# A change to a kernel

A Trainium2 kernel in raw Bass. Each change is traced through the code before it is run; then its result is given, and at the end why.

## The inputs

From the reference program:

~~~python
D_MODEL = 1024
BATCH = 1
SEQ = 256
DEPTH = 2
GRID_W = 64
CTX_LEN = 256
N_MOD = 9
SC_WIDTH = 512
SC_KSIZE = 3
ML_HEADS = 4
ML_DQK = 128
ML_DV = 256
ML_CHUNK = 64
ML_QK_W = ML_HEADS * ML_DQK
ML_V_W = ML_HEADS * ML_DV
DA_HEADS = 4
DA_HALF = 64
DA_DV = 2 * DA_HALF
DA_QK_W = DA_HEADS * 2 * DA_HALF
DA_V_W = DA_HEADS * DA_DV
Q_BLOCK = 128
ROPE_BASE = 10000.0
FFN_HIDDEN = 2816
ALPHA = (2 * DEPTH) ** 0.25
BETA = (8 * DEPTH) ** -0.25
LN_EPS = 1e-5
kernel_name = 'hybrid_conv_mlstm_diffattn_prefix_block'
_drawn_inputs = setup_inputs
def setup_inputs(seed: int = 0) -> dict:
    key = jax.random.key(seed)
    ks = iter(jax.random.split(key, 32))
    def nrm(shape, s):
        return jax.random.normal(next(ks), shape, jnp.float32) * s
    n_in = sum(mixer_split_sizes())
    f_off = 3 * SC_WIDTH + 2 * ML_QK_W + 2 * ML_V_W + 2 * ML_HEADS
    forget_bias = jnp.tile(jnp.linspace(3.0, 6.0, ML_HEADS, dtype=jnp.float32), 2)
    return {
        'x': nrm((BATCH, SEQ, D_MODEL), 1.0),
        'c': nrm((BATCH, D_MODEL), 1.0),
        'ctx': nrm((BATCH, CTX_LEN, D_MODEL), 1.0),
        'c_ctx': nrm((D_MODEL,), 1.0),
        'w_ada': nrm((DEPTH, D_MODEL, N_MOD * D_MODEL), 0.5 * D_MODEL ** -0.5),
        'b_ada': nrm((DEPTH, N_MOD * D_MODEL), 0.02),
        'ln_g': 1.0 + nrm((DEPTH, 3, D_MODEL), 0.02),
        'ln_b': nrm((DEPTH, 3, D_MODEL), 0.02),
        'ffn1_up': nrm((DEPTH, D_MODEL, 2 * FFN_HIDDEN), D_MODEL ** -0.5),
        'ffn1_down': nrm((DEPTH, FFN_HIDDEN, D_MODEL), BETA * FFN_HIDDEN ** -0.5),
        'ffn2_up': nrm((DEPTH, D_MODEL, 2 * FFN_HIDDEN), D_MODEL ** -0.5),
        'ffn2_down': nrm((DEPTH, FFN_HIDDEN, D_MODEL), BETA * FFN_HIDDEN ** -0.5),
        'w_in': nrm((DEPTH, D_MODEL, n_in), D_MODEL ** -0.5),
        'b_in': nrm((DEPTH, n_in), 0.02).at[:, f_off:f_off + 2 * ML_HEADS].add(forget_bias),
        'conv_w': nrm((DEPTH, SC_KSIZE, SC_WIDTH), SC_KSIZE ** -0.5),
        'w_sc': nrm((DEPTH, SC_WIDTH, D_MODEL), BETA * SC_WIDTH ** -0.5),
        'w_ml': nrm((DEPTH, ML_V_W, D_MODEL), BETA * ML_V_W ** -0.5),
        'w_da': nrm((DEPTH, DA_V_W, D_MODEL), BETA * DA_V_W ** -0.5),
        'w_o': nrm((DEPTH, D_MODEL, D_MODEL), BETA * D_MODEL ** -0.5),
        'lam_q1': nrm((DEPTH, DA_HALF), 0.1),
        'lam_k1': nrm((DEPTH, DA_HALF), 0.1),
        'lam_q2': nrm((DEPTH, DA_HALF), 0.1),
        'lam_k2': nrm((DEPTH, DA_HALF), 0.1),
        'da_norm_g': 1.0 + nrm((DEPTH, DA_DV), 0.02),
    }
def setup_inputs(seed=0):
    import zlib
    import numpy as np
    out = dict(_drawn_inputs(seed))
    spreads = {}
    factors = {'lam_q1': 3.371, 'lam_k1': 8.0, 'lam_q2': 8.0, 'lam_k2': 8.0, 'da_norm_g': 45.346}
    for name, (base, spread) in spreads.items():
        noise = np.random.default_rng([zlib.crc32(name.encode()), seed]).standard_normal(out[name].shape)
        drawn = base * np.exp(spread * noise) if base else spread * noise
        out[name] = jnp.asarray(drawn.astype(out[name].dtype))
    for name, factor in factors.items():
        out[name] = (out[name] * factor).astype(out[name].dtype)
    return out
~~~

## The kernel

This version passes the check below. Parts that the changes do not touch are left out, as marked.

~~~python
import math
import numpy as np
import concourse.bass as bass
from concourse import mybir
F32 = mybir.dt.float32
F32R = mybir.dt.float32r
ACT = mybir.ActivationFunctionType
ALU = mybir.AluOpType
AXX = mybir.AxisListType.X
P = 128
D = 1024
KD = D // P
SEG = 256
TOK = 2 * SEG
TT = TOK // P
DEPTH = 2
FH = 2816
KF = FH // P
# ... lines 19 to 23 left out
DA_HALF = 64
# ... lines 25 to 28 left out
DOWN_K = [range(0, 6), range(6, 12), range(12, 17), range(17, 22)]
LAST_K = [range(0, 6), range(6, 12), range(12, 18), range(18, 22)]
RAW = 2
RAW_LATE = 4
SPLIT = 4
CH_UP, CH_DOWN, CH_PROJ, CH_WO = 2 * KF, 4 * KD, 48, KD
BLOCK = 4 * P
# ... lines 36 to 39 left out
UP_BODIES, DOWN_BODIES = KF // 2, KD // 2
ADA_UP = UP_BODIES - 2
# ... lines 42 to 44 left out
ADA_STEP = {0: 0, 1: 1, 2: 2, 4: 3}
assert ADA_OF[1, "up0"] + ADA_UP == ADA_OF[1, "down0"] == DEPTH * ADA_BLOCKS - ADA_DOWN[1]
NORMS = 3 * DEPTH
LAG = (0, 0, 2, 4)
STAGE_SPLITS = [(b, j) for b in range(4) for j in range(4 if b < 2 else 3)]
# ... lines 50 to 55 stand in the diff
def is_wo(n):
    return n % 3 == 2
def seg_order(n):
    if n >= 5:
        return [LAT]
    return [LAT, CTX] if n == 4 else [CTX, LAT]
def pivot_tiles(n):
    return 3 if is_wo(n) else 6
# ... lines 64 to 70 left out
def centre_index(n, k):
    return CENTRED_WO.index(k) if is_wo(n) else k
def before(n, count, first=1):
# ... lines 74 to 82 left out
def segs_before(n):
    return before(n, lambda m: len(seg_order(m)))
# ... lines 85 to 88 left out
def u_count(n, order, k):
    return items_before(n, 0) + len(ITEM) * order + ITEM_OF[k] + 1
def xn_count(n, order, k):
    return items_before(n, 1) + len(ITEM) * order + ITEM_OF[k] + 1
# ... lines 93 to 142 left out
    for step in order:
        if step[0] in EVAC_ENGINE:
# ... lines 145 to 194 left out
    for layer in range(DEPTH):
# ... lines 196 to 203 left out
BASES, CHUNKS = bases()
# ... lines 205 to 210 left out
def raw_place(base, c, i=0, step=0):
# ... lines 212 to 219 left out
    before = LATE // RAW - 1 if slot < RAW else 0
# ... lines 221 to 234 left out
def build(nc, x, c, ctx, c_ctx, w_ada, b_ada, ln_g, ln_b, ffn1_up, ffn1_down, ffn2_up, ffn2_down,
# ... lines 236 to 238 left out
    def at(name, shape, dtype, offset=None):
        size = int(np.prod(shape[1:])) * 4
        if offset is None:
            offset = spot[0]
            spot[0] += (size + 31) // 32 * 32
        return nc.alloc_sbuf_tensor_at(name, shape, dtype, offset=offset)
    h = at("h", [P, KD, TOK], F32)
    u_at = spot[0]
    u_hi = at("u_hi", [P, KD, TOK], F32R)
    u_lo = at("u_lo", [P, KD, TOK], F32R)
# ... lines 249 to 261 left out
    mod_a = at("mod_a", [P, KD, 2], F32)
    mod_b = at("mod_b", [P, KD, 2], F32)
# ... lines 264 to 266 left out
    neg_lam = at("neg_lam", [P, DEPTH], F32)
    lam_e = at("lam_e", [P, DEPTH, 2], F32)
    gate_bias = at("gate_bias", [P, DEPTH], F32)
    small = at("small", [P, 16], F32)
# ... lines 271 to 276 stand in the diff
    assert spot[0] <= 229368, spot[0]
    KB = 1024
    ada_acc = [scr[4][:, :], ada_acc1[:, :]]
    ada_in_up = at("ada_in_up", [P, 2, 2 * BLOCK], F32, region + 88 * KB)
    ada_in_down = at("ada_in_down", [P, 2, 2 * BLOCK], F32, region + 96 * KB)
    g_hi = at("g_hi", [P, KF, TOK], F32R, region)
    g_lo = at("g_lo", [P, KF, TOK], F32R, region + KF * TOK * 4)
# ... lines 284 to 344 left out
        return isinstance(r, int) and r in APART
# ... lines 346 to 348 left out
    def split_views(r, slot, raw_slot, kn):
# ... lines 350 to 354 left out
        else:
            own, seg = apart_rows(r)
# ... lines 357 to 359 left out
    def weight_tiles(r, slot, k):
        own = slice(k * P, (k + 1) * P)
# ... lines 362 to 365 left out
        rows_of, seg = apart_rows(r)
        own = slice(seg.start + k % 2 * P, seg.start + (k % 2 + 1) * P)
# ... lines 368 to 376 left out
    ps = [nc.alloc_psum_tensor(f"ps{i}", [P, 512], F32) for i in range(8)]
    mean_of, spread_of = (ps[6], ps[4]), (ps[7], ps[5])
    LAST_DOWN = (4, 5)
    def sem(name):
        return nc.alloc_semaphore(name)
    const_in, x_landed, rows_in, lam_landed, gate_in, wg_landed = (
        sem(n) for n in ("const_in", "x_landed", "rows_in", "lam_landed", "gate_in", "wg_landed"))
# ... lines 384 to 387 left out
        sem(n) for n in ("cs_split", "stage_hi_done", "stage_lo_done", "stage_used"))
    zeroed = sem("zeroed")
    rows_turned, cols_ready, cs_ready, lam_dot, lam_exp = (
        sem(n) for n in ("rows_turned", "cols_ready", "cs_ready", "lam_dot", "lam_exp"))
    x_turned, hi_done, lo_done, chunk_used, evac_act, evac_dve = (
        sem(n) for n in ("x_turned", "hi_done", "lo_done", "chunk_used", "evac_act", "evac_dve"))
    ada_copied, ada_done, ada_ev, g_hi_done, g_ready, sum_done = (
        sem(n) for n in ("ada_copied", "ada_done", "ada_ev", "g_hi_done", "g_ready", "sum_done"))
    ada_in = [sem(f"ada_in{i}") for i in range(2)]
    ada_mul, ada_turned, ada_totalled = (sem(n) for n in ("ada_mul", "ada_turned", "ada_totalled"))
    ln_pivot, ln_pivot_out, ln_cent, ln_sq, ln_added, ln_rest = (
        sem(n) for n in ("ln_pivot", "ln_pivot_out", "ln_cent", "ln_sq", "ln_added", "ln_rest"))
    ln_cols, ln_mean, ln_var, ln_std, ln_inverse, ln_spread, ln_xn, half_done = (
        sem(n) for n in ("ln_cols", "ln_mean", "ln_var", "ln_std", "ln_inverse", "ln_spread", "ln_xn", "half_done"))
    cols_mod, u_hi_done, u_ready, h_ready = (sem(n) for n in ("cols_mod", "u_hi_done", "u_ready", "h_ready"))
    yf_ready, y_hi_done, y_ready = (sem(n) for n in ("yf_ready", "y_hi_done", "y_ready"))
    v_turned, v_placed, rot_done, rope_done = (sem(n) for n in ("v_turned", "v_placed", "rot_done", "rope_done"))
    wg_ready, mg_done, gate_act, gate_dve, gate_turn = (
        sem(n) for n in ("wg_ready", "mg_done", "gate_act", "gate_dve", "gate_turn"))
    ng_ready, s_ready, e_ready, pw_ready = (sem(n) for n in ("ng_ready", "s_ready", "e_ready", "pw_ready"))
    num_ready, hsum_ready, h_turned, ht_ready = (sem(n) for n in ("num_ready", "hsum_ready", "h_turned", "ht_ready"))
    sc_ready, smax_ready, p_ready, wgt_ready, wgt_turned, wt_ready, o_ready, o_copied, o_sq = (
        sem(n) for n in ("sc_ready", "smax_ready", "p_ready", "wgt_ready", "wgt_turned", "wt_ready",
                         "o_ready", "o_copied", "o_sq"))
    o_std, o_scaled, o_turned, yda_f, yda_h, yda_ready = (
        sem(n) for n in ("o_std", "o_scaled", "o_turned", "yda_f", "yda_h", "yda_ready"))
    ada_summed = sem("ada_summed")
    z_part, z_sum, z_hi_done, z_ready = (sem(n) for n in ("z_part", "z_sum", "z_hi_done", "z_ready"))
# ... lines 416 to 421 stand in the diff
        if isinstance(value, int) and value <= 0:
            return
        eng.wait_ge(s, value)
    def halves(t0):
        return [(0, slice(0, SEG)), (1, slice(SEG, TOK))] if t0 == 0 else [(1, slice(SEG, TOK))]
    def t0_of(layer, x_only=True):
        return SEG if layer == DEPTH - 1 and x_only else 0
# ... lines 429 to 431 left out
        layer, i = (n - 1) // 3, (n - 1) % 3
# ... lines 433 to 440 left out
    def branch_done(n, k, order):
        layer, i = (n - 1) // 3, (n - 1) % 3
        return BASES[layer, ("down0", "wo", "down1")[i]][2] + branch_index(n, k, order) + 1
# ... lines 444 to 465 left out
    def proj_done(layer, n):
        kind, i = NTH_PROJ[n]
        _, _, a, d = PLANS[layer][kind, i]
        _, a0, d0 = BASES[layer, "proj"]
# ... lines 470 to 473 left out
    def gate_free(layer, n):
        if n < 4:
            return proj_done(layer, CH_PROJ - 4 + n)
        step = GATE_CHUNKS[layer][n - 4]
        _, a0, d0 = BASES[layer, "gate"]
# ... lines 479 to 483 left out
    for layer in range(DEPTH):
# ... lines 485 to 592 left out
        for layer in range(DEPTH):
# ... lines 594 to 605 left out
    def _(pe):
# ... lines 607 to 627 left out
        for b in range(4):
            for j in range(4):
# ... lines 630 to 634 left out
                for e in range(2):
                    k, own = 2 * j + e, slice(e * BLOCK, (e + 1) * BLOCK)
# ... lines 637 to 661 left out
        def chunk(r, slot, bank, parts, cols_of, first=True, last=True, ready=None, signal=chunk_used,
                  after_k=None, then=None):
            pe.wait_ge(lo_done, r + 1)
            for n, (a_hi, a_lo) in enumerate(parts):
                wh, wl = weight_tiles(r, slot, n)
                a, b = first and n == 0, last and n == len(parts) - 1
                if ready is not None:
                    pe.wait_ge(ready[0], ready[1] + n)
                pe.matmul(ps[bank][:, cols_of], wh, a_hi, start=a, stop=False)
                pe.matmul(ps[bank][:, cols_of], wh, a_lo, start=False, stop=False)
                m = pe.matmul(ps[bank][:, cols_of], wl, a_hi, start=False, stop=b)
                if n == len(parts) - 1:
                    m.then_inc(signal, 1)
                if n == after_k:
                    then()
        def of(hi, lo, ks, cols_of):
            return [(hi[:, k, cols_of], lo[:, k, cols_of]) for k in ks]
        def pivot(n):
            pe.wait_ge(sum_done, sums_before(n) + pivot_tiles(n))
            t = slice(norm_t0(n), TOK)
            pe.matmul(ps[6][:, t], mean_w, scr[5][:, t], start=True, stop=True).then_inc(ln_pivot, 1)
        def halves_of(seg):
            return [slice(seg.start + t * P, seg.start + (t + 1) * P) for t in range(2)]
        def statistics(n, order):
            _, seg = seg_order(n)[order]
            one = mean_w[:, 0:1]
            pe.wait_ge(ln_rest, segs_before(n) + order + 1)
            for t, tok in enumerate(halves_of(seg)):
                pe.matmul(spread_of[order][:, t:t + 1], scr[5][:, tok], one, start=True, stop=True)
            pe.wait_ge(ln_added, added_before(n) + branch_index(n, KD - 1, order))
            for t, tok in enumerate(halves_of(seg)):
                m = pe.matmul(spread_of[order][:, 2 + t:3 + t], scr[2][:, tok], one, start=True, stop=True)
            m.then_inc(ln_cols, 1)
            pe.matmul(mean_of[order][:, seg], mean_w, scr[5][:, seg], start=True, stop=True).then_inc(ln_mean, 1)
        def spread(n, order):
            _, seg = seg_order(n)[order]
            pe.wait_ge(ln_inverse, segs_before(n) + order + 1)
            for t, tok in enumerate(halves_of(seg)):
                m = pe.matmul(spread_of[order][:, tok], stat[:, order, 6 + t:7 + t].to_broadcast([P, P]), ident,
# ... lines 701 to 706 stand in the diff
                for q in range(4):
                    nth = step - LAG[q]
                    if not 0 <= nth < len(items):
                        continue
                    order, seg, k = items[nth]
                    if nth == 0:
                        pe.wait_ge(lo_done, base + q + 1)
                        if n and is_wo(n):
                            pe.wait_ge(evac_dve, branch_done(n, 4 + q, len(orders) - 1))
# ... lines 716 to 724 stand in the diff
                    if step == STATS_AFTER + is_wo(n):
# ... lines 726 to 731 stand in the diff
            block = ADA_OF.get((layer, f"up{f}"))
            begin = ADA_BEGIN.get((layer, f"up{f}"))
            if n == 0:
# ... lines 735 to 740 stand in the diff
                    chunk(base + q + 4 * i, (base + q) % SPLIT, q, of(u_hi, u_lo, range(KD), t), t)
                    if q == 0 and block is not None and (not isinstance(i, int) or begin <= i < begin + ADA_UP):
                        ada_columns(block - begin + i)
            if n == 0:
# ... lines 745 to 747 left out
            with pe.Fori(3, UP_BODIES - 1) as i:
                body(i)
            body(UP_BODIES - 1)
        def down(layer, f):
            base, a0, d0 = BASES[layer, f"down{f}"]
            t = slice(t0_of(layer) if f else 0, TOK)
            n = 3 * layer + 2 * f + 1
            pe.wait_ge(evac_act, a0 - 1)
            pe.wait_ge(evac_dve, d0 - 1)
            block = ADA_OF.get((layer, f"down{f}"))
            def part(q, i, cols_of, signal=chunk_used, bank=None, after_k=None, then=None):
                r = base + q + 8 * i
                ks = (LAST_K if is_apart(r) else DOWN_K)[q % 4]
# ... lines 761 to 800 left out
        def proj(layer, step):
            r, n, _, _ = PLANS[layer][step]
            base, a0, d0 = BASES[layer, "proj"]
# ... lines 804 to 942 left out
        def mixer(layer):
# ... lines 944 to 962 left out
            base, a0, d0 = BASES[layer, "wo"]
# ... lines 964 to 972 left out
            if len(segs) == 2:
                for e in range(4):
                    pe.wait_ge(evac_dve, d0 + 1 + e)
                    part(e, 1, segs[0][1], half_done)
                for e in range(4):
                    pe.wait_ge(evac_dve, branch_done(n, 4 + e, 0))
                    if e == 0:
                        part(e, 1, segs[1][1], after_k=5, then=lambda: statistics(n, 0))
                    elif e == 1:
                        part(e, 1, segs[1][1], after_k=3, then=lambda: spread(n, 0))
                    else:
                        part(e, 1, segs[1][1])
            else:
# ... lines 986 to 993 stand in the diff
            mixer(layer)
            up(layer, 1, 3 * layer + 2)
            down(layer, 1)
        for q in range(2):
            pe.wait_ge(h_ready, KD * 6 + 4 * (q + 1))
            for s in range(2):
                n = 2 * q + s
                for k in range(4):
                    m = pe.transpose(ps[n][:, k * P:(k + 1) * P], h[:, 4 * q + k, SEG + s * P:SEG + (s + 1) * P], ident)
                m.then_inc(out_turned, 1)
    @block.scalar
    def _(act):
        chain = [0]
        def link(ins):
            chain[0] += 1
            ins.then_inc(act_chain, 1)
            act.wait_ge(act_chain, chain[0])
        def silu_table():
            act.activation(small[:, 15:16], small[:, 0:1], ACT.Silu)
        def split(r, slot, place, kn=KD):
            wait(act, chunk_used, split_room(r))
# ... lines 1015 to 1018 left out
        def ahead(base, c, i=0, step=0, kn=KD):
            r = base + c + SPLIT
            if isinstance(i, int) and r + step * i >= CHUNKS:
                return
            split(r + step * i, r % SPLIT, raw_place(base, c + SPLIT, i, step), kn)
# ... lines 1024 to 1043 left out
        act.activation(cs[:, :, 1], cols[:, 3, 68:76], ACT.Silu).then_inc(cs_ready, 1)
# ... lines 1045 to 1052 left out
        def modulate(n, order, ks):
            s, seg = seg_order(n)[order]
            for k in ks:
                if k == 0 and order == 0:
                    act.wait_ge(cols_mod, n + 1)
                item, done = ITEM_OF[k], u_count(n, order, 0) - 1
                if n:
                    act.wait_ge(ln_xn, xn_count(n, order, k))
                if item >= 3:
                    act.wait_ge(u_ready, done + item - 1)
                elif order:
                    act.wait_ge(u_ready, done - 1 if item < 2 else done)
                act.activation(u32_of(n, k), h[:, k, seg], ACT.Identity, scale=mod_a[:, k, s:s + 1],
                               bias=mod_b[:, k, s:s + 1])
                m = act.activation(u_hi[:, k, seg], h[:, k, seg], ACT.Identity, scale=mod_a[:, k, s:s + 1],
# ... lines 1068 to 1073 stand in the diff
                act.activation(h[:, k, t], h[:, k, t], ACT.Identity, scale=res_g[:, k:k + 1],
                               bias=res_b[:, k:k + 1]).then_inc(h_ready, 1)
        def squares(n, ks, order=0):
            for k in ks:
                own = branch_index(n, k, order)
                if k < pivot_tiles(n):
                    act.wait_ge(ln_cent, KD * (n - 1) + centre_index(n, k) + 1)
                else:
                    act.wait_ge(evac_dve, branch_done(n, k, order))
                if k < full_tiles(n):
                    t, dst = slice(norm_t0(n), TOK), scr[2] if k == 0 else scr[k % 2]
                    earlier = k - 2
                else:
                    t, dst = seg_order(n)[order][1], scr[1]
                    earlier = own - 1
                if k and earlier > 0:
                    act.wait_ge(ln_added, added_before(n) + earlier)
                act.activation(dst[:, t], h[:, k, t], ACT.Square).then_inc(ln_sq, 1)
        def pivot_out(n):
            t = slice(norm_t0(n), TOK)
            act.wait_ge(ln_pivot, n)
            act.activation(scr[3][:, t], ps[6][:, t], ACT.Copy, scale=KD / pivot_tiles(n)).then_inc(ln_pivot_out, 1)
        def deviation(n, order):
            act.wait_ge(ln_var, segs_before(n) + order + 1)
            act.activation(stat[:, order, 4:6], stat[:, order, 2:4], ACT.Sqrt, bias=small[:, 0:1]).then_inc(ln_std, 1)
        def sqrt_table():
            act.activation(small[:, 15:16], small[:, 0:1], ACT.Sqrt)
        def up(layer, f):
            base, a0, d0 = BASES[layer, f"up{f}"]
            t0 = t0_of(layer) if f else 0
# ... lines 1104 to 1109 stand in the diff
                    act.wait_ge(chunk_used, base + q + 1 + 4 * i)
                    if q % 2 == 0:
                        act.wait_ge(evac_dve, d0 - 1 + 2 * i + q // 2)
                        act.activation(scr[q // 2][:, t0:TOK], ps[q][:, t0:TOK], ACT.Silu).then_inc(evac_act, 1)
                    else:
                        act.wait_ge(evac_dve, d0 + 1 + 2 * i + q // 2)
                        act.activation(g_hi[:, 2 * i + q // 2, t0:TOK], scr[2 + q // 2][:, t0:TOK], ACT.Copy
                                       ).then_inc(g_hi_done, 1)
                    if q == 2 and block is not None and (not isinstance(i, int) or begin <= i < begin + ADA_UP):
                        ada_totals(block - begin + i)
                    if isinstance(i, int) and i == 0:
# ... lines 1121 to 1126 left out
        def ada_totals(block):
            act.wait_ge(ada_turned, block - 3)
            wait(act, ada_ev, block)
            for s in range(2):
                for t in range(4):
                    own = ps[4 + s][:, t * P:(t + 1) * P]
# ... lines 1133 to 1187 left out
        def proj(layer, step):
            kind, i = step
            base, a0, d0 = BASES[layer, "proj"]
# ... lines 1191 to 1310 left out
        def gated_chunk(layer, step):
            kind, k = step
            base, a0, d0 = BASES[layer, "gate"]
            n, t0 = GATE_CHUNKS[layer].index(step), t0_of(layer)
            ahead(base, n, kn=(GATE_CHUNKS[layer] + [("gs", 0)] * 4)[n + SPLIT][0] in ("sc", "da") and 4 or KD)
            if kind in SIGMOIDS:
# ... lines 1317 to 1333 left out
                act.activation(gate_temp(step)[:, t0:TOK], ps[n % 4][:, t0:TOK], ACT.Tanh, scale=0.5,
                               bias=cols[:, ct, cc:cc + 1]).then_inc(evac_act, 1)
# ... lines 1336 to 1338 left out
        def mixer(layer):
# ... lines 1340 to 1364 left out
            base = BASES[layer, "wo"][0]
            n = 3 * layer + 2
            sqrt_table()
            for e in range(3):
                ahead(base, e, 0, 4)
            pivot_out(n)
            ahead(base, 3, 0, 4)
            squares(n, (0, 1, 2, 3))
            if len(seg_order(n)) == 2:
                squares(n, (4, 5, 6, 7), 0)
                deviation(n, 0)
                ahead(base, 0, 1, 4)
                squares(n, (4,), 1)
                modulate(n, 0, (0,))
                ahead(base, 1, 1, 4)
                squares(n, (5,), 1)
                modulate(n, 0, (1, 2))
                squares(n, (6,), 1)
                ahead(base, 2, 1, 4)
                modulate(n, 0, (3,))
                squares(n, (7,), 1)
                ahead(base, 3, 1, 4)
                modulate(n, 0, (4, 5))
                deviation(n, 1)
# ... lines 1389 to 1404 stand in the diff
        modulate(0, 0, (0, 1))
        split(2, 2, raw_place(2, 0))
        modulate(0, 0, (2, 3))
        split(3, 3, raw_place(3, 0))
        modulate(0, 0, (4, 5, 6, 7))
        modulate(0, 1, range(KD))
# ... lines 1411 to 1414 left out
        for layer in range(DEPTH):
# ... lines 1416 to 1419 left out
        for layer in range(DEPTH):
# ... lines 1421 to 1431 left out
    def _(pool):
        def late_sums(n):
            for order, (_, seg) in enumerate(seg_order(n)):
                for k in POOL_TILES:
                    own = branch_index(n, k, order)
                    pool.wait_ge(evac_dve, branch_done(n, k, order))
                    if k > POOL_TILES[0]:
                        pool.wait_ge(rest_added, rests_before(n) + len(POOL_TILES) * order + k - POOL_TILES[0])
                    a = h[:, k - 1, seg] if k == pivot_tiles(n) + 1 else scr[5][:, seg]
                    pool.tensor_tensor(scr[5][:, seg], a, h[:, k, seg], ALU.add).then_inc(rest_added, 1)
                    pool.wait_ge(ln_sq, squares_before(n) + own + 1)
                    pool.wait_ge(ln_added, added_before(n) + own - 1)
                    pool.tensor_tensor(scr[2][:, seg], scr[2][:, seg], scr[1][:, seg], ALU.add).then_inc(ln_added, 1)
        for layer in range(DEPTH):
            pool.wait_ge(chunk_used, BASES[layer, "down0"][0] + 4 * KD)
# ... lines 1447 to 1452 stand in the diff
        def link(ins):
            chain[0] += 1
            ins.then_inc(dve_chain, 1)
            dve.wait_ge(dve_chain, chain[0])
# ... lines 1457 to 1460 left out
        def after(value):
            dve.wait_ge(dve_chain, value)
        def split(r, slot, place, kn=KD):
            dve.wait_ge(hi_done, r + 1)
            wait(dve, chunk_used, split_room(r))
            hi, lo, whole = split_views(r, slot, place[0], kn)
            dve.tensor_tensor(lo, whole, hi.bitcast(F32), ALU.subtract).then_inc(lo_done, 1)
        def ahead(base, c, i=0, step=0, kn=KD):
            r = base + c + SPLIT
            if isinstance(i, int) and r + step * i >= CHUNKS:
                return
            split(r + step * i, r % SPLIT, raw_place(base, c + SPLIT, i, step), kn)
# ... lines 1473 to 1492 left out
        def ada_place(block, layer, total):
            first = 4 * block - layer * MODT
            m0 = 4 * block
            if isinstance(block, int):
                bias, dst = cols[:, layer, first:first + 4], mods[:, m0:m0 + 4, :]
            else:
                bias, dst = cols[:, layer, bass.ds(first, 4)], mods[:, bass.ds(m0, 4), :]
# ... lines 1500 to 1519 left out
        def halved_biases():
            dve.wait_ge(cols_ready, 4)
            for layer in range(DEPTH):
                for kind, n in (("mo", KD), ("gs", 3 * KD)):
                    ct, cc = bias_at(layer, SEC[kind])
                    own = cols[:, ct, cc:cc + n]
# ... lines 1526 to 1545 left out
        dve.engine_nop().then_inc(cols_mod, 1)
        def columns(n):
# ... lines 1548 to 1551 left out
            else:
                m0 = next_mods(n)
                shift, scale = mods[:, m0:m0 + KD, :], mods[:, m0 + KD:m0 + 2 * KD, :]
# ... lines 1555 to 1558 left out
                dve.tensor_scalar(res_g[:, :], g, ALPHA, None, ALU.mult)
                link(dve.tensor_scalar(res_b[:, :], b, ALPHA, None, ALU.mult))
            dve.engine_nop().then_inc(cols_mod, 1)
        def low_half(n, order, item):
            _, seg = seg_order(n)[order]
            ks = ITEM[item]
            k = slice(ks[0], ks[-1] + 1)
            dve.wait_ge(u_hi_done, u_count(n, order, ks[0]))
            if len(ks) == 1:
                whole = u32_of(n, ks[0]).unsqueeze(1)
# ... lines 1569 to 1574 stand in the diff
            t = slice(norm_t0(n), TOK)
            dve.wait_ge(ln_pivot_out, n)
            for k in ks:
                dve.tensor_tensor(h[:, k, t], h[:, k, t], scr[3][:, t], ALU.subtract).then_inc(ln_cent, 1)
        def add_squares(n, ks, order=0):
            for k in ks:
                own = branch_index(n, k, order)
                dve.wait_ge(ln_sq, squares_before(n) + own + 1)
                if own > 1:
                    dve.wait_ge(ln_added, added_before(n) + own - 1)
                t = slice(norm_t0(n), TOK) if k < full_tiles(n) else seg_order(n)[order][1]
                src = scr[k % 2] if k < full_tiles(n) else scr[1]
                dve.tensor_tensor(scr[2][:, t], scr[2][:, t], src[:, t], ALU.add).then_inc(ln_added, 1)
        def add_rest(n, k, order):
            _, seg = seg_order(n)[order]
            dve.wait_ge(evac_dve, branch_done(n, k, order))
# ... lines 1591 to 1605 left out
        def variance(n, order):
            dve.wait_ge(ln_cols, segs_before(n) + order + 1)
            own = stat[:, order, :]
            link(dve.tensor_copy(own[:, 0:4], spread_of[order][:, 0:4]))
            link(dve.tensor_tensor(own[:, 4:6], own[:, 0:2], own[:, 0:2], ALU.mult))
            dve.tensor_tensor(own[:, 2:4], own[:, 2:4], own[:, 4:6], ALU.subtract).then_inc(ln_var, 1)
        def inverse(n, order):
            dve.wait_ge(ln_std, segs_before(n) + order + 1)
            dve.reciprocal(stat[:, order, 6:8], stat[:, order, 4:6]).then_inc(ln_inverse, 1)
        def take_mean(n, order, k0, k1):
            _, seg = seg_order(n)[order]
            dve.wait_ge(ln_mean, segs_before(n) + order + 1)
            dve.wait_ge(evac_dve, branch_done(n, KD - 1, order))
            return mark(dve.tensor_tensor(h[:, k0:k1, seg], h[:, k0:k1, seg], over(mean_of[order][:, seg], k1 - k0),
                                          ALU.subtract))
        def scaled(n, order, item):
            _, seg = seg_order(n)[order]
            ks = ITEM[item]
            k = slice(ks[0], ks[-1] + 1)
            dve.wait_ge(ln_spread, segs_before(n) + order + 1)
            dve.tensor_tensor(h[:, k, seg], h[:, k, seg], over(spread_of[order][:, seg], len(ks)), ALU.mult
                              ).then_inc(ln_xn, 1)
        def without_mean(n, order):
            variance(n, order)
            inverse(n, order)
            first = take_mean(n, order, 0, 4)
            return first, take_mean(n, order, 4, KD)
        def all_items(n, order, taken, splits_of=None):
# ... lines 1634 to 1673 left out
        def up(layer, f):
            base, a0, d0 = BASES[layer, f"up{f}"]
            g0 = KF * (2 * layer + f)
# ... lines 1677 to 1679 left out
            def body(i):
                has, inner = block is not None, not isinstance(i, int)
                mac = has and (inner or begin - 1 <= i < begin - 1 + ADA_UP)
                add = has and (inner or begin <= i < begin + ADA_UP)
                mac = mac and (inner or i >= 1)
                for q in range(4):
# ... lines 1686 to 1690 left out
                    if q % 2:
                        dve.wait_ge(chunk_used, base + q + 1 + 4 * i)
                        dve.wait_ge(evac_act, a0 + e + 1 + 2 * i)
                        dve.tensor_tensor(scr[2 + e][:, t0:TOK], scr[e][:, t0:TOK], ps[q][:, t0:TOK], ALU.mult
                                          ).then_inc(evac_dve, 1)
                    if mac and not first:
                        ada_products(ada_in_up, block - begin + 1 + i, q)
                    if q % 2:
                        dve.wait_ge(g_hi_done, g0 + e + 1 + 2 * i)
                        dve.tensor_tensor(g_lo[:, 2 * i + e, t0:TOK], scr[2 + e][:, t0:TOK],
                                          g_hi[:, 2 * i + e, t0:TOK].bitcast(F32), ALU.subtract
# ... lines 1702 to 1707 stand in the diff
                lambdas()
            for i in range(1, PEELED):
                body(i)
            with dve.Fori(PEELED, UP_BODIES - 2) as i:
                body(i)
            body(UP_BODIES - 2)
            body(UP_BODIES - 1)
        def ada_products(stage2, block, j, es=range(2)):
# ... lines 1716 to 1719 left out
            for e in es:
                for s in range(2):
                    w, by = stage2[:, j % 2, e * BLOCK:(e + 1) * BLOCK], cs[:, 2 * j + e, s:s + 1]
                    if j == 0 and e == 0:
                        dve.tensor_scalar(ada_acc[s], w, by, None, ALU.mult).then_inc(ada_mul, 1)
# ... lines 1725 to 1728 left out
        def down(layer, f):
            base, _, d0 = BASES[layer, f"down{f}"]
# ... lines 1731 to 1761 left out
            if two:
# ... lines 1763 to 1771 left out
                taken = take_mean(n, 0, 0, 4)
# ... lines 1773 to 1777 left out
                taken = take_mean(n, 0, 4, KD)
# ... lines 1779 to 2009 left out
        def gated_chunk(layer, step):
            kind, k = step
            base, a0, d0 = BASES[layer, "gate"]
# ... lines 2013 to 2045 left out
        def mixer(layer):
# ... lines 2047 to 2069 left out
                    head_scales(layer)
                elif step[0] == "turn_o":
                    attention_low(layer)
                elif step[0] == "turn_v":
                    turn_v(layer, step[1])
# ... lines 2075 to 2080 stand in the diff
                add_branch(e, e, t0, d0 + e + 1, s0 + e)
                ahead(base, e, 0, 4)
            centre(n, (3, 4))
            dve.wait_ge(chunk_used, base + 4)
            late_branch(n, 3, 3, 0)
            ahead(base, 3, 0, 4)
            centre(n, (0, 1, 2))
            if len(seg_order(n)) == 2:
# ... lines 2089 to 2102 left out
                taken = take_mean(n, 0, 0, 4)
                dve.wait_ge(chunk_used, base + 5)
# ... lines 2105 to 2109 left out
                taken = take_mean(n, 0, 4, KD)
                low_half(n, 0, 0)
                dve.wait_ge(chunk_used, base + 6)
# ... lines 2113 to 2116 left out
                dve.wait_ge(chunk_used, base + 7)
# ... lines 2118 to 2122 left out
                dve.wait_ge(chunk_used, base + 8)
                late_branch(n, 7, 3, 1)
                add_rest(n, 7, 1)
                scaled(n, 0, 4)
                add_squares(n, (7,), 1)
                ahead(base, 3, 1, 4)
                low_half(n, 0, 3)
                variance(n, 1)
                inverse(n, 1)
                low_half(n, 0, 4)
# ... lines 2133 to 2167 stand in the diff
        split(2, 2, raw_place(2, 0))
        low_half(0, 0, 2)
        split(3, 3, raw_place(3, 0))
        for item in range(3, len(ITEM)):
            low_half(0, 0, item)
        for item in range(len(ITEM)):
            low_half(0, 1, item)
            if item < 4:
                ada_products(ada_in_up, ADA_OF[0, "up0"], item // 2, [item % 2])
# ... lines 2177 to 2179 left out
        for layer in range(DEPTH):
# ... lines 2181 to 2207 left out
def kernel(**inputs):
# ... lines 2209 to 2212 left out
    for name in _INS + ["consts"]:
        a = constants() if name == "consts" else np.ascontiguousarray(inputs[name])
        arrays[f"in_{name}"] = a
        args.append(nc.dram_tensor(f"in_{name}", a.shape, mybir.dt.from_np(a.dtype), kind="ExternalInput").ap())
    args.append(nc.dram_tensor("out_0", (1, SEG, D), F32, kind="ExternalOutput").ap())
# ... lines 2218 to 2220 left out
~~~

## The check

Each version is built for the chip and then run in the instruction-level simulator with its race detector on. The run must end, and the outputs must be finite and agree with the reference within bounds. A version can fail by a data race, a semaphore race, a deadlock, NaN or inf, wrong values, a read of memory that it has not written, or a refusal by the build. The simulator fills memory that was never written with NaN and refuses most reads of bytes that still belong to an earlier tile.

## Change 1, to the kernel above

~~~diff
--- before.py
+++ after.py
@@ -50,6 +50,8 @@
 STATS_AFTER, SPREAD_AFTER = 2, 4
 CENTRED_WO = (3, 4, 0, 1, 2, 5, 6, 7)
 POOL_TILES = (4, 5, 6)
+DEFERRED = 5
+WIDE = SEG + 2
 ITEM = [[0], [1], [2, 3], [4, 5], [6, 7]]
 ITEM_OF = [0, 1, 2, 2, 3, 3, 4, 4]
 CTX, LAT = (0, slice(0, SEG)), (1, slice(SEG, TOK))
@@ -271,6 +273,7 @@
     wg_in = at("wg_in", [P, KD, 16], F32)
     att = at("att", [P, 2, 10], F32)
     stat = at("stat", [P, 2, 8], F32)
+    up_col = at("up_col", [P, 4, 2], F32)
     region = spot[0] = (spot[0] + P - 1) // (2 * P) * (2 * P) + P
     spot[0] += 96 * 1024
     scr = [at(f"scr{i}", [P, TOK], F32) for i in range(6)]
@@ -416,6 +419,9 @@
     gate_abs = sem("gate_abs")
     out_turned, out_ready, out_done = (sem(n) for n in ("out_turned", "out_ready", "out_done"))
     wg_cleared, rest_added = sem("wg_cleared"), sem("rest_added")
+    extra_ready, up_cols, up_spread, up_moved, up_scaled = (
+        sem(n) for n in ("extra_ready", "up_cols", "up_spread", "up_moved", "up_scaled"))
+    delta, inverse_std = scr[5][:, 0:SEG], scr[5][:, SEG:TOK]
     dve_chain = sem("dve_chain")
     act_chain = sem("act_chain")
     def wait(eng, s, value):
@@ -701,6 +707,8 @@
                               start=True, stop=True)
             m.then_inc(ln_spread, 1)
         def interleaved(base, n):
+            if n == DEFERRED:
+                pe.wait_ge(extra_ready, 1)
             orders = seg_order(n)[0:1] if n == 4 else seg_order(n)
             items = [(order, seg, k) for order, (_, seg) in enumerate(orders) for k in range(KD)]
             for step in range(len(items) + LAG[3]):
@@ -716,9 +724,10 @@
                     if q == 0:
                         pe.wait_ge(u_ready, u_count(n, order, k))
                     wh, wl = (w[:, (base + q) % SPLIT, k * P:(k + 1) * P] for w in (w_hi, w_lo))
-                    pe.matmul(ps[q][:, seg], wh, u_hi[:, k, seg], start=(k == 0), stop=False)
-                    pe.matmul(ps[q][:, seg], wh, u_lo[:, k, seg], start=False, stop=False)
-                    m = pe.matmul(ps[q][:, seg], wl, u_hi[:, k, seg], start=False, stop=(k == KD - 1))
+                    own = slice(0, WIDE) if n == DEFERRED else seg
+                    pe.matmul(ps[q][:, own], wh, u_hi[:, k, own], start=(k == 0), stop=False)
+                    pe.matmul(ps[q][:, own], wh, u_lo[:, k, own], start=False, stop=False)
+                    m = pe.matmul(ps[q][:, own], wl, u_hi[:, k, own], start=False, stop=(k == KD - 1))
                     if nth == len(items) - 1:
                         m.then_inc(chunk_used, 1)
                 if n and len(seg_order(n)) == 2:
@@ -726,6 +735,11 @@
                         statistics(n, 1)
                     if step == SPREAD_AFTER + is_wo(n):
                         spread(n, 1)
+                if n == DEFERRED:
+                    if step == 4:
+                        statistics(n, 0)
+                    if step == 6:
+                        spread(n, 0)
         def up(layer, f, n):
             base, a0, d0 = BASES[layer, f"up{f}"]
             t = slice(t0_of(layer) if f else 0, TOK)
@@ -735,6 +749,17 @@
                 pe.wait_ge(evac_act, a0)
                 pe.wait_ge(evac_dve, d0)
             interleaved(base, n)
+            def deferred(i):
+                for q in range(4):
+                    pe.wait_ge(up_moved, 4 * i + q - 3)
+                    chunk(base + q + 4 * i, (base + q) % SPLIT, q, of(u_hi, u_lo, range(KD), slice(0, WIDE)),
+                          slice(0, WIDE))
+            if n == DEFERRED:
+                deferred(1)
+                deferred(2)
+                with pe.Fori(3, UP_BODIES) as i:
+                    deferred(i)
+                return
             def body(i):
                 for q in range(4):
                     pe.wait_ge(evac_act if q % 2 == 0 else evac_dve, (a0 if q % 2 == 0 else d0) - 1 + 2 * i + q // 2)
@@ -986,8 +1011,6 @@
                 for e in range(4):
                     pe.wait_ge(evac_dve, d0 + 1 + e)
                     part(e, 1, segs[0][1])
-                statistics(n, 0)
-                spread(n, 0)
         for layer in range(DEPTH):
             up(layer, 0, 3 * layer)
             down(layer, 0)
@@ -1068,6 +1091,18 @@
                                    bias=mod_b[:, k, s:s + 1])
                 if k == ITEM[item][-1]:
                     m.then_inc(u_hi_done, 1)
+        def scaled_high(n, ks):
+            for k in ks:
+                if k < pivot_tiles(n):
+                    act.wait_ge(ln_cent, KD * (n - 1) + centre_index(n, k) + 1)
+                else:
+                    act.wait_ge(evac_dve, branch_done(n, k, 0))
+                if k == 0:
+                    act.wait_ge(cols_mod, n + 1)
+                m = act.activation(u_hi[:, k, 0:SEG], h[:, k, SEG:TOK], ACT.Identity, scale=mod_a[:, k, 1:2],
+                                   bias=small[:, 1:2])
+                if k == ITEM[ITEM_OF[k]][-1]:
+                    m.then_inc(u_hi_done, 1)
         def residual(n, ks):
             t = slice(SEG if n >= 4 else 0, TOK)
             for k in ks:
@@ -1104,6 +1139,33 @@
             block = ADA_OF.get((layer, f"up{f}"))
             begin = ADA_BEGIN.get((layer, f"up{f}"))
             n = 3 * layer + 2 * f
+            lat = slice(SEG, TOK)
+            def deferred(i):
+                for q in range(4):
+                    ahead(base, q, i, 4)
+                    act.wait_ge(chunk_used, base + q + 1 + 4 * i)
+                    act.activation(up_col[:, q, :], ps[q][:, SEG:WIDE], ACT.Copy).then_inc(up_cols, 1)
+                    if q % 2:
+                        act.wait_ge(up_cols, 4 * i + q)
+                        act.wait_ge(up_scaled, 4 * i + q)
+                        act.activation(scr[q // 2][:, lat], scr[q // 2][:, lat], ACT.Silu,
+                                       bias=up_col[:, q - 1, 1:2]).then_inc(evac_act, 1)
+                    elif not (isinstance(i, int) and i == q == 0):
+                        deferred_high(2 * i + q // 2 - 1, 1 - q // 2)
+                    if isinstance(i, int) and i == 2:
+                        act.wait_ge(ln_xn, xn_count(n, 0, 2 * q + 1))
+                        residual(n, (2 * q, 2 * q + 1))
+            def deferred_high(p, e):
+                act.wait_ge(evac_dve, d0 + 1 + p)
+                act.activation(g_hi[:, p, lat], scr[2 + e][:, lat], ACT.Copy).then_inc(g_hi_done, 1)
+            if n == DEFERRED:
+                for i in range(3):
+                    deferred(i)
+                with act.Fori(3, UP_BODIES - 1) as i:
+                    deferred(i)
+                deferred(UP_BODIES - 1)
+                deferred_high(KF - 1, 1)
+                return
             def body(i):
                 for q in range(4):
                     ahead(base, q, i, 4)
@@ -1389,16 +1451,23 @@
                 modulate(n, 0, (6, 7))
                 modulate(n, 1, range(KD))
             else:
+                scaled_high(n, (0, 1, 2, 3))
                 squares(n, (4,), 0)
                 ahead(base, 0, 1, 4)
                 squares(n, (5,), 0)
+                scaled_high(n, (4, 5))
                 ahead(base, 1, 1, 4)
-                squares(n, (6, 7), 0)
+                squares(n, (6,), 0)
+                scaled_high(n, (6,))
+                ahead(base, 2, 1, 4)
+                squares(n, (7,), 0)
+                scaled_high(n, (7,))
+                ahead(base, 3, 1, 4)
                 deviation(n, 0)
-                ahead(base, 2, 1, 4)
-                modulate(n, 0, (0, 1))
-                ahead(base, 3, 1, 4)
-                modulate(n, 0, range(2, KD))
+                act.wait_ge(ln_mean, segs_before(n) + 1)
+                act.activation(delta, mean_of[0][:, SEG:TOK], ACT.Copy).then_inc(up_spread, 1)
+                act.wait_ge(ln_spread, segs_before(n) + 1)
+                act.activation(inverse_std, spread_of[0][:, SEG:TOK], ACT.Copy).then_inc(up_spread, 1)
             silu_table()
         act.wait_ge(evac_act, 4)
         act.wait_ge(evac_dve, 4)
@@ -1447,6 +1516,11 @@
             for w in (wg_hi, wg_lo):
                 pool.memset(w[:, :, :].bitcast(F32), 0.0).then_inc(wg_cleared, 1)
             late_sums(3 * layer + 2)
+        pool.wait_ge(up_spread, 2)
+        for n in range(CH_UP):
+            own = scr[n % 4 // 2 + (2 if n % 2 else 0)][:, SEG:TOK]
+            pool.wait_ge(up_moved, n + 1)
+            pool.tensor_tensor(own, own, inverse_std, ALU.mult).then_inc(up_scaled, 1)
     @block.vector
     def _(dve):
         chain = [0]
@@ -1569,6 +1643,19 @@
             else:
                 whole = u32(n, item)[:, :].rearrange("p (k t) -> p k t", k=2)
             dve.tensor_tensor(u_lo[:, k, seg], whole, u_hi[:, k, seg].bitcast(F32), ALU.subtract).then_inc(u_ready, 1)
+        def scaled_low(n, item):
+            ks = ITEM[item]
+            dve.wait_ge(u_hi_done, u_count(n, 0, ks[0]))
+            for k in ks:
+                m = dve.scalar_tensor_tensor(u_lo[:, k, 0:SEG], h[:, k, SEG:TOK], mod_a[:, k, 1:2],
+                                             u_hi[:, k, 0:SEG].bitcast(F32), ALU.mult, ALU.subtract)
+            m.then_inc(u_ready, 1)
+        def extra_columns():
+            a, b = (v[:, :, SEG:SEG + 2] for v in (u_hi, u_lo))
+            dve.tensor_scalar(a[:, :, 0], mod_a[:, :, 1], -1.0, None, ALU.mult)
+            link(dve.tensor_copy(a[:, :, 1], mod_b[:, :, 1]))
+            dve.scalar_tensor_tensor(b[:, :, 0], mod_a[:, :, 1], -1.0, a[:, :, 0].bitcast(F32), ALU.mult, ALU.subtract)
+            dve.tensor_tensor(b[:, :, 1], mod_b[:, :, 1], a[:, :, 1].bitcast(F32), ALU.subtract).then_inc(extra_ready, 1)
         def over(a, n):
             return a.unsqueeze(1).to_broadcast([P, n, SEG])
         def centre(n, ks):
@@ -1702,6 +1789,44 @@
                                           ).then_inc(g_ready, 1)
                 if add:
                     ada_add(block - begin + i, (block - begin + (i if isinstance(i, int) else PEELED)) // ADA_BLOCKS)
+            n, lat, taken = 3 * layer + 2 * f, slice(SEG, TOK), []
+            def deferred(i):
+                for q in range(4):
+                    ahead(base, q, i, 4)
+                    dve.wait_ge(chunk_used, base + q + 1 + 4 * i)
+                    dve.wait_ge(up_cols, 4 * i + q + 1)
+                    dve.scalar_tensor_tensor(scr[q // 2 + 2 * (q % 2)][:, lat], delta, up_col[:, q, 0:1],
+                                             ps[q][:, 0:SEG], ALU.mult, ALU.add).then_inc(up_moved, 1)
+                    if not (isinstance(i, int) and i == 0 and q < 2):
+                        (deferred_low if q % 2 else deferred_product)(2 * i + q // 2 - 1, 1 - q // 2)
+                    if isinstance(i, int) and i == 1:
+                        if q < 2:
+                            taken.append(take_mean(n, 0, 4 * q, 4 * q + 4))
+                        else:
+                            after(taken[q - 2])
+                            for item in ((0, 1, 2), (3, 4))[q - 2]:
+                                if item == 2:
+                                    after(taken[1])
+                                scaled(n, 0, item)
+            def deferred_product(p, e):
+                dve.wait_ge(up_scaled, 2 * p + 2)
+                dve.wait_ge(evac_act, a0 + p + 1)
+                dve.scalar_tensor_tensor(scr[2 + e][:, lat], scr[2 + e][:, lat], up_col[:, 2 * e + 1, 1:2],
+                                         scr[e][:, lat], ALU.add, ALU.mult).then_inc(evac_dve, 1)
+            def deferred_low(p, e):
+                dve.wait_ge(g_hi_done, g0 + p + 1)
+                dve.tensor_tensor(g_lo[:, p, lat], scr[2 + e][:, lat], g_hi[:, p, lat].bitcast(F32),
+                                  ALU.subtract).then_inc(g_ready, 1)
+            if n == DEFERRED:
+                dve.wait_ge(up_spread, 1)
+                deferred(0)
+                deferred(1)
+                with dve.Fori(2, UP_BODIES - 1) as i:
+                    deferred(i)
+                deferred(UP_BODIES - 1)
+                deferred_product(KF - 1, 1)
+                deferred_low(KF - 1, 1)
+                return
             body(0)
             if base == 0:
                 halved_biases()
@@ -2075,6 +2200,8 @@
             gate_columns(layer, 1, 0.5)
             base, _, d0 = BASES[layer, "wo"]
             n = 3 * layer + 2
+            if n == DEFERRED:
+                extra_columns()
             s0 = sums_before(n)
             for e in range(3):
                 dve.wait_ge(chunk_used, base + e + 1)
@@ -2133,35 +2260,29 @@
                 taken = take_mean(n, 1, 0, 4), take_mean(n, 1, 4, KD)
                 all_items(n, 1, taken)
             else:
+                scaled_low(n, 0)
+                scaled_low(n, 1)
                 dve.wait_ge(chunk_used, base + 5)
                 late_branch(n, 4, 0, 0)
                 centre(n, (5, 6, 7))
                 add_squares(n, (1, 2, 3))
+                scaled_low(n, 2)
                 ahead(base, 0, 1, 4)
                 dve.wait_ge(chunk_used, base + 6)
                 late_branch(n, 5, 1, 0)
                 ahead(base, 1, 1, 4)
+                scaled_low(n, 3)
                 dve.wait_ge(chunk_used, base + 7)
                 late_branch(n, 6, 2, 0)
+                ahead(base, 2, 1, 4)
                 dve.wait_ge(chunk_used, base + 8)
                 late_branch(n, 7, 3, 0)
                 add_rest(n, 7, 0)
                 add_squares(n, (7,), 0)
-                taken = without_mean(n, 0)
-                after(taken[0])
-                scaled(n, 0, 0)
-                scaled(n, 0, 1)
-                ahead(base, 2, 1, 4)
-                low_half(n, 0, 0)
-                after(taken[1])
-                scaled(n, 0, 2)
-                low_half(n, 0, 1)
+                scaled_low(n, 4)
                 ahead(base, 3, 1, 4)
-                scaled(n, 0, 3)
-                low_half(n, 0, 2)
-                scaled(n, 0, 4)
-                low_half(n, 0, 3)
-                low_half(n, 0, 4)
+                variance(n, 0)
+                inverse(n, 0)
         low_half(0, 0, 0)
         split(1, 1, raw_place(1, 0))
         low_half(0, 0, 1)
~~~

### Trace

1. Hunks in order.
 - Constants `DEFERRED = 5`, `WIDE = 258`.
 - `up_col` [P,4,2] F32, 32 bytes per partition.
 - Five semaphores; `delta` and `inverse_std` are the two halves of `scr[5]`.
 - PE `interleaved`: for n=5 the columns become 0:258 of `u_hi`/`u_lo` and of banks 0-3. It first waits `extra_ready`; `statistics(n, 0)` and `spread(n, 0)` move to steps 4 and 6.
 - PE `up`: a `deferred` loop gated by `up_moved`.
 - PE wo, one-segment arm: the statistics and spread calls are removed.
 - ACT: `scaled_high`, writing `u_hi[:, k, 0:SEG]`.
 - ACT `up`: `deferred` and `deferred_high` use `up_col`, `scr[0..3]`, `evac_act`, `g_hi_done`.
 - ACT mixer, one-segment arm: `modulate` replaced by `scaled_high`, then copies into `scr[5]`.
 - Pool: 44 multiplies by `inverse_std`.
 - DVE: `scaled_low`, `extra_columns`, `deferred` with its product and low steps.
 - DVE mixer: `extra_columns()` is called, and the one-segment arm is reordered around `scaled_low`.

2. Arithmetic. Columns 256 and 257 hold `-mod_a` and `mod_b`, so PSUM columns 256:258 give W(-a) and W(b). DVE forms `delta * up_col[:, q, 0:1] + ps`, Pool multiplies by the inverse deviation, and `up_col[:, q, 1:2]` is added as a SiLU bias or in the product. That reproduces W((h-mean)·inv·a + b). The bias `small[:, 1:2]` has to be zero; its initialisation is left out, so nothing is concluded from it.

3. Scratch names. DVE writes `scr[q // 2 + 2 * (q % 2)]`: q=0,1,2,3 give 0,2,1,3. Pool's `scr[n % 4 // 2 + (2 if n % 2 else 0)]` gives 0,2,1,3 for n=0..3. The last trip, i=10, gives n=40..43 and `up_moved` 41..44, which matches `CH_UP = 44`.

4. Bank reuse in the deferred loop. For i=1, q=0 PE waits `up_moved` 1, the move of chunk 0 out of bank 0. ACT also reads that bank, but DVE waits `up_cols` 4i+q+1 before its move, so `up_moved` covers both readers. For i=10, q=3 the wait is 40, chunk 39 from bank 3. The two readers never overlap in a bank, which matters because the Trainium skill's PSUM page counts read against read in one bank and quadrant as a collision.

5. Is `spread_of[0]`, bank 7, read by ACT and DVE at once? DVE's `scaled` first runs in `deferred(1)` at q=2, after `deferred_product(2, ...)` waited `up_scaled` 6. Pool raises that only after `up_spread` 2, so ACT's copy has finished. Bank 6 is covered by DVE's `up_spread` 1 wait.

6. Counters in the deferred phase. `evac_act`, `evac_dve`, `g_hi_done` and `g_ready` each rise once per p in 0..21, 22 in all, equal to two per body over 11 bodies before. The product waits `a0 + p + 1`, the high half `d0 + 1 + p`. The totals for `down` stay the same.

7. The wo tail, n=5, on ACT. The sequence is `pivot_out(n)`, `ahead(base, 3, 0, 4)`, `squares(n, (0, 1, 2, 3))`, then the one-segment arm, since `seg_order(5)` is `[LAT]`. The first new call there is `scaled_high(n, (0, 1, 2, 3))`, so `u_hi_done` for item 0 comes after all four squares have issued. What do those squares wait for? `pivot_tiles(5)` is 3, so k=0,1,2 wait for `ln_cent` and k=3 for `branch_done(n, 3, 0)`. Both are met by DVE before its own arm: `late_branch(n, 3, 3, 0)` and `centre(n, (0, 1, 2))`.

8. There is a second wait in `squares`: `if k and earlier > 0: act.wait_ge(ln_added, added_before(n) + earlier)`. In the full-tile case `earlier = k - 2`; k=1 gives -1 and k=2 gives 0, with no wait, and k=3 gives 1. Square 3 goes to `scr[1]`, which square 1 used, so it needs `added_before(5) + 1`. `full_tiles` is left out. If it were below 4, k=3 would take `earlier = own - 1`; with one segment `own` is 3, so the wait would be for 2. Either way at least one addition of layer 1's wo norm must finish first.

9. Who makes that first addition? `ln_added` is raised by DVE `add_squares` and by Pool `late_sums`. Pool starts at k=4 and needs `evac_dve` at `branch_done(5, 4, 0)`, then `ln_added` at `added_before + own - 1`, which is 3 for tile 4. It cannot supply number 1. Could an unseen DVE helper add square 1 earlier? Square 1 itself waits for `ln_cent` of tile 1, index 3 in `CENTRED_WO`, which DVE raises only in `centre(n, (0, 1, 2))`, the last call before the arm. So the only source is `add_squares(n, (1, 2, 3))` inside the arm.

10. DVE's arm in order: `scaled_low(n, 0)`, `scaled_low(n, 1)`, the wait on `base + 5`, `late_branch(n, 4, 0, 0)`, `centre(n, (5, 6, 7))`, and only then `add_squares(n, (1, 2, 3))`. The first of these executes `dve.wait_ge(u_hi_done, u_count(n, 0, ks[0]))` with ks[0]=0. That is `items_before(5, 0) + 1`, item 0 of norm 5, signalled by `scaled_high` at k=0.

11. Could an earlier surplus satisfy that wait? `u_hi_done` rises once per item, and `low_half` already waited on this same `u_count` for item 0 in the passing order; a surplus would have let it read `u_hi` before ACT wrote it. So the wait needs this norm's own write.

12. The ring is closed. ACT stands at square 3 waiting for `ln_added` from `add_squares(n, (1,))`. DVE stands in `scaled_low(n, 0)` waiting for `u_hi_done` from `scaled_high`, which ACT issues only after square 3. Before the change DVE reached `add_squares` after `late_branch` and `centre` with no wait on `u_hi`, so square 3 could proceed. Both queues issue in program order, so neither can step past its wait.

13. Remaining engines. PE's wo parts for e=4..7 need no result of this ring until banks and chunks run out, and then it stops in `interleaved` at `evac_dve` for `branch_done(5, 4, 0)`, never raised. Pool stops on the same value. No other engine raises either missing count.

14. Weighing. The deferred loop's banks, counters and scratch names agree. The unseen zero in `small` and the aliases of the `u` region are open, but the ACT/DVE ring lies before the up phase and holds on every schedule. The forecast is a hang in layer 1's wo norm, between square 3 and `scaled_low(n, 0)`.

Verdict before the run: it deadlocks (chance of passing: 4 in 100).

### Result

The version deadlocked.

~~~text
DeadlockException: Deadlock detected!
simulate(): machine quiescent with 9 timeline(s) still parked — deadlock:
  Core 0: DVE waits for ACT, ACT waits for PL, PL waits for DVE.
  The program has branches, so an instruction said to be still to come may never run.
  Core 0: DVE is stuck at I-21946 (TensorScalarPtr, kernel.py:1650): u_hi_done (Sem172) is 50 and must be >= 51. ACT I-16329 (Activation, kernel.py:1102) would add 1, but comes 2 instructions after I-16326, where ACT is stuck; 4 more instructions would add to it.
  Core 0: ACT is stuck at I-16326 (Activation, kernel.py:1126): ln_added (Sem161) is 38 and must be >= 39. PL I-16768 (TensorTensor, kernel.py:1513) would add 1, but comes 2 instructions after I-16765, where PL is stuck; 13 more instructions would add to it.
  Core 0: PL is stuck at I-16765 (TensorTensor, kernel.py:1510): evac_dve (Sem145) is 188 and must be >= 189. DVE I-21951 (TensorScalarPtr, kernel.py:1690) would add 1, but comes 3 instructions after I-21946, where DVE is stuck; 19 more instructions would add to it.
  Core 0: SP is stuck at I-1321 (DMACopy, kernel.py:515): lo_done (Sem142) is 436 and must be >= 437. DVE I-21969 (TensorTensor, kernel.py:1541) would add 1, but comes 15 instructions after I-21946, where DVE is stuck; 47 more instructions would add to it.
  Core 0: PE is stuck at I-12218 (Eve
~~~

## Trying a fix

Step 12 found this ring: DVE's `u_hi_done` 50, needing 51, is `scaled_low(n, 0)`; ACT's `ln_added` 38, needing 39, is square 3. Pool's `evac_dve` 188 follows. Repair must put `add_squares(n, (1, 2, 3))` before the first two `scaled_low` calls, leaving ACT's shared order unchanged.

~~~diff
--- before.py
+++ after.py
@@ -2261,10 +2261,10 @@
                 all_items(n, 1, taken)
             else:
-                scaled_low(n, 0)
-                scaled_low(n, 1)
                 dve.wait_ge(chunk_used, base + 5)
                 late_branch(n, 4, 0, 0)
                 centre(n, (5, 6, 7))
                 add_squares(n, (1, 2, 3))
+                scaled_low(n, 0)
+                scaled_low(n, 1)
                 scaled_low(n, 2)
                 ahead(base, 0, 1, 4)
~~~

DVE now evacuates tile 4 and adds squares 1 to 3 before waiting on `u_hi_done`, so square 3 and then `scaled_high` can run. Counts and `u_ready` order stay unchanged, and the later item, `ahead` and Pool waits resolve in order. The hidden risks are the zero in `small[:, 1:2]`, the aliases of `u_hi` and `u_lo` when `extra_columns` writes, and races that the hang concealed. The printed deferred phase agrees, so passing is more likely than not. Chance of passing: 66 in 100.

The patched version passed the check.

The run confirms that DVE's order closed the ring; small's bias and the `u` aliases are backed by the simulator alone, as the patched version was not run on a chip. It cures the fault, giving up low halves of tiles 0 and 1 before tile 4's branch. The cause's "Repair must put" is too strong: `scaled_high(n, (0, 1, 2))` ahead of square 3 would also open the ring. No printed place needs the same repair.

## Why change 1 failed

The deciding rule is that a wait holds back everything behind it on its own in-order queue: the code gives the waits, and the Trainium skill's TensorE page calls ACT and DVE strict FIFO. Before the change, DVE's one-segment arm had no `u_hi_done` wait ahead of `add_squares(n, (1, 2, 3))`, which protected square 3. A chip would hang too (not run).

The trace in hindsight. Steps 7 to 12 decided it and hold. The run's 39 also settles step 8's alternative: square 3 needed one addition, so it took the full-tile case. The message draws the ring through Pool, whose next addition would raise `ln_added`; that addition itself waits for three earlier ones of this norm, so the missing first one is DVE's, as step 9 has it.

Step 13 is false where PE "stops in `interleaved` at `evac_dve`". `pe.wait_ge(lo_done, base + q + 1)` stands before that wait, and the first up chunk's split, `ahead(base, 0, 1, 4)`, lies behind DVE's block. The same step's "e=4..7" is also wrong: the loop is `range(4)`, over chunks 4 to 7.

Step 2 rightly left the zero bias open.

To carry over. When a consumer's wait is moved earlier on one in-order queue, list what that queue still had to issue for the producer's queue to reach the awaited increment, here the addition that frees a reused scratch tile.
